# A change to a kernel

A Trainium2 kernel in raw Bass. Each change is traced through the code before it is run; then its result is given, and at the end why.

## The inputs

From the reference program:

~~~python
D_MODEL = 1024
BATCH = 1
SEQ = 512
DEPTH = 1
CHUNK = 64
Q_BLOCK = 128
MIX_WIDTH = D_MODEL
CONV_CH = MIX_WIDTH // 2
CONV_K = 31
N_HEADS = 8
V_HEAD_DIM = (MIX_WIDTH - CONV_CH) // N_HEADS
QK_NOPE_DIM = 64
QK_ROPE_DIM = 32
QK_HEAD_DIM = QK_NOPE_DIM + QK_ROPE_DIM
Q_LORA_RANK = D_MODEL // 4
KV_LORA_RANK = D_MODEL // 8
ROPE_THETA = 10000.0
IN_WIDTH = 2 * CONV_CH + Q_LORA_RANK + KV_LORA_RANK + QK_ROPE_DIM
N_GROUPS = 4
EXPERTS_PER_GROUP = 8
N_EXPERTS = N_GROUPS * EXPERTS_PER_GROUP
TOP_K = 2
D_EXPERT = D_MODEL // 4
EPS = 1e-6
DEPTH_2 = 2
HEAD_DIM = 64
SWA_Q_HEADS = 8
SWA_KV_HEADS = 2
SWA_G = SWA_Q_HEADS // SWA_KV_HEADS
DSA_Q_HEADS = 8
DSA_KV_HEADS = 1
DSA_G = DSA_Q_HEADS // DSA_KV_HEADS
IDX_HEADS = 8
IDX_DIM = 32
TOPK_MAX = 256
WINDOW = 128
BLOCK = 128
PLE_DIM = 256
MIX_WIDTH_2 = (SWA_Q_HEADS + DSA_Q_HEADS) * HEAD_DIM
D_FF = -(-(8 * D_MODEL) // (3 * 256)) * 256
DN_ALPHA = (2 * DEPTH_2) ** 0.25
DN_BETA = (8 * DEPTH_2) ** -0.25
NEG = -1e30
def setup_inputs(seed=0):
    out = dict(first_inputs(seed))
    for name, value in second_inputs(seed + 1).items():
        if name != "x":
            out[name + "_2"] = value
    return out
def setup_inputs(seed=0):
    import zlib
    import numpy as np
    out = dict(_drawn_inputs(seed))
    spreads = {}
    factors = {'b_ada': 4.89,
     'norm_mix': 8.0,
     'conv_b': 8.0,
     'conv_ln_g': 8.0,
     'conv_ln_b': 8.0,
     'q_a_norm': 8.0,
     'kv_a_norm': 8.0,
     'q_norm': 8.0,
     'k_norm': 8.0,
     'norm_ffn': 7.461,
     'b_group': 64.0,
     'b_expert': 8.0,
     'attn_sinks_2': 8.0,
     'idx_k_g_2': 64.0,
     'idx_k_b_2': 64.0}
    for name, (base, spread) in spreads.items():
        noise = np.random.default_rng([zlib.crc32(name.encode()), seed]).standard_normal(out[name].shape)
        drawn = base * np.exp(spread * noise) if base else spread * noise
        out[name] = __import__('jax').numpy.asarray(drawn.astype(out[name].dtype))
    for name, factor in factors.items():
        out[name] = (out[name] * factor).astype(out[name].dtype)
    return out
~~~

## The kernel

This version passes the check below. Parts that the changes do not touch are left out, as marked.

~~~python
from contextlib import ExitStack
import numpy as np
import concourse.bass as bass
from concourse import mybir
P = 128
F32, F32R, BF16, I32 = mybir.dt.float32, mybir.dt.float32r, mybir.dt.bfloat16, mybir.dt.int32
ALU = mybir.AluOpType
ACT = mybir.ActivationFunctionType
AX = mybir.AxisListType.X
S, D = 512, 1024
T, C8 = S // P, D // P
CONV, TAPS = 512, 31
# ... lines 13 to 21 left out
NE = NG * EPG
FE = D // 4
EPS, LN_EPS = 1e-6, 1e-5
NEG = -1e30
HD = 64
FF = 2816
FC = FF // P
PLE = 256
KTOP = 128
LAYERS = 2
# ... lines 32 to 43 stand in the diff
ROUND = 12582912.0
QA, KA, VA, QB, KB, VB, QI, KI, WI = 0, 512, 640, 768, 1280, 1344, 1408, 1664, 1696
IN_CUTS = [(QI, IN2), (QA, KA), (KA, QB), (QB, KB), (KB, QI)]
TURNED = [("qi", 0), ("qi", 1), ("ki", 0), ("qa", 0), ("qa", 1), ("qa", 2), ("qa", 3), ("ka", 0), ("ka", 1),
          ("kb", 0), ("qb", 0), ("qb", 1), ("qb", 2), ("qb", 3)]
WINDOWED = [*range(1, T), 0]
# ... lines 50 to 57 left out
class Banks:
    def __init__(self, before=None):
        self.before = before or [0] * 8
# ... lines 61 to 63 left out
    def take(self, key, bank=None, among=8):
        if bank is None:
            bank = self.next % among
            self.next = bank + 1
        self.where[key] = (bank, self.uses[bank])
        self.uses[bank] += 1
class Chain:
    def __init__(self, eng, sem):
        self.eng, self.sem, self.n = eng, sem, 0
# ... lines 73 to 83 left out
def plan_first():
# ... lines 85 to 99 left out
        for half in range(2):
# ... lines 101 to 113 left out
    for t in range(T):
        b.take(("o", t), bank=6 + t % 2)
# ... lines 116 to 124 left out
        for half in range(2):
# ... lines 126 to 136 left out
def plan_layer(before):
    b = Banks(before)
    for t in range(T):
        for half in range(2):
# ... lines 141 to 159 left out
    for n, (kind, t, h) in enumerate(UNITS):
        if h == 0:
            b.take(("o", kind, t), bank=6 + (n // 8) % 2)
        b.take(("s", kind, t, h), bank=n % 4)
        if n < T - 2:
            b.take(("in", n + 2, 4), bank=7)
        b.take(("pT", kind, t, h), bank=4 + n % 2)
        if n in TURN_AT:
            b.take(TURNED[TURN_AT[n]], bank=7)
# ... lines 169 to 172 left out
        for half in range(2):
# ... lines 174 to 180 left out
        for half in range(2):
            b.take(("pp", t, half))
    for half in range(2):
        b.take(("x1T", T - 1, half))
    for t in range(T):
        for half in range(2):
            b.take(("pg", t, half))
    for t in range(T):
        for half in range(2):
            b.take(("dn", t, half), bank=2 * t + half)
    return b
def split_product(pe, ps, x, w, start, stop):
    xh, xl = x
    wh, wl = w
    pe.matmul(ps, xh, wh, start=start, stop=False)
    pe.matmul(ps, xh, wl, start=False, stop=False)
    return pe.matmul(ps, xl, wh, start=False, stop=stop)
def build(nc, i, out, stop=None):
    ctx = ExitStack()
    with ctx:
        arena = ctx.enter_context(nc.sbuf_tensor("arena", [P, ARENA], F32))
        origin = nc.sbuf_base - 4 * ARENA
        def part(name, off, *shape, dt=F32R):
            ap = nc.alloc_sbuf_tensor_at(name, [P, int(np.prod(shape))], dt, offset=origin + 4 * off)[:]
            if len(shape) == 2:
                return ap.rearrange("p (a b) -> p a b", a=shape[0])
            if len(shape) == 3:
                return ap.rearrange("p (a b c) -> p a b c", a=shape[0], b=shape[1])
            return ap
        def at(off, *shape, dt=F32):
            n = int(np.prod(shape))
            ap = arena[:, off:off + n]
            if dt == BF16:
                ap = arena[:, off:off + n // 2].bitcast(BF16)
            elif dt == I32:
                ap = ap.bitcast(I32)
            if len(shape) == 2:
                return ap.rearrange("p (a b) -> p a b", a=shape[0])
            if len(shape) == 3:
                return ap.rearrange("p (a b c) -> p a b c", a=shape[0], b=shape[1])
            if len(shape) == 4:
                return ap.rearrange("p (a b c d) -> p a b c d", a=shape[0], b=shape[1], c=shape[2])
            return ap
        cursor = [0]
        def new(*shape, dt=F32):
            o = cursor[0]
            n = int(np.prod(shape))
            cursor[0] += (n + 1) // 2 if dt == BF16 else n
            cursor[0] += cursor[0] % 2
            return at(o, *shape, dt=dt)
        def sem(name):
            return ctx.enter_context(nc.semaphore(name))
        bank = [ctx.enter_context(nc.psum_tensor(f"bank{n}", [P, 512], F32)) for n in range(8)]
# ... lines 234 to 250 left out
        first_small = cursor[0]
# ... lines 252 to 276 left out
        end_small, cursor[0] = cursor[0], first_small
# ... lines 278 to 291 left out
        assert cursor[0] <= end_small
        cursor[0] = end_small
        gate_a = new(D)
        gate_f = new(D)
        cursor[0] += -cursor[0] % 8
        X = new(T, D)
        H = new(T, D)
        HT = new(C8, S)
        base = cursor[0]
        rt0 = base
        ada_w = [at(base, C8, 512), at(base + 4096, C8, 512)]
        w_out = at(base, C8, D)
        off = base + 8192
# ... lines 305 to 338 left out
        xtmp = at(off + 1024, 2, 512)
        off += 2048
        assert off <= ARENA, off
        H0 = cursor[0] - C8 * S - T * D
        Q = at(H0, T, NH, QK)
# ... lines 344 to 361 stand in the diff
            ap = at(off, *shape, dt=dt)
            off += int(np.prod(shape))
            assert off <= ARENA, off
            return ap
        L = route(T, NG + NE)
        ramp = route(NE)
        slot0 = route(NE)
        ids_i = route(T, 2, dt=I32)
        ids = route(T, 2)
        gred = route(T, 4)
        geq = route(T, NG)
        gexp = route(T, NG)
        gsel = route(T, NG)
        ML = route(T, NE)
        tmp32 = route(T, NE)
        OH = [route(T, NE) for _ in range(2)]
        MM = route(T, NE)
        wts = route(T, 2)
        ered = route(T, 8)
        rank = route(T, NE)
        cnt = route(NE)
        pre = [route(NE) for _ in range(2)]
        off_e = route(NE)
        win_f = route(T, NE)
        win = route(T * NE + 2, dt=I32)
        rounds_f = route(4)
        rounds = route(2, dt=I32)
        dest_f = route(2, T, 2)
        dest = route(2, T, 2, dt=I32)
# ... lines 391 to 396 stand in the diff
        o = offB
        for a, b in IN_CUTS[1:]:
            w_in2.append(at(o, C8, b - a))
            o += C8 * (b - a)
        assert FC * S <= C8 * rest
# ... lines 402 to 409 left out
        pg_hi = part("w_pg_hi", offB, C8, D)
# ... lines 411 to 415 left out
        gu_lo = [part("gate_up_lo0", offB + C8 * rest, 2, C8, P), part("gate_up_lo1", H0, 2, C8, P)]
        HT_hi = part("ht_hi", H0 + T * D, C8, S)
        a_hi = [part(f"product_hi{n}", H0 + 2 * D + n * S, S) for n in range(2)]
        a_lo = [part(f"product_lo{n}", H0 + 3 * D + n * S, S) for n in range(2)]
        o = offB + C8 * IN2
        w_o2 = at(o, C8, D)
        gu_hi = [part(f"gate_up_hi{n}", o + 4 * D + n * 2 * D, 2, C8, P) for n in range(2)]
        dn_hi1, dn_lo1 = part("down_hi1", o + 4 * D, D), part("down_lo1", o + 5 * D, D)
        lnin_g = at(o, D)
        lnin_b = at(o + D, D)
        gu = [part(f"gate_up_whole{n}", o + n * 2 * D, 2, C8, P, dt=F32) for n in range(2)]
        o += C8 * D
        PJ = at(o, T, IN2)
        HT_lo = part("ht_lo", o, C8, S)
        SF = at(o + C8 * S, 2, S)
        o += T * IN2
        w_pg = part("w_pg_whole", o, C8, D, dt=F32)
        pg_lo = part("w_pg_lo", o, C8, D)
        w_dn = part("down_whole", o, DN_SLOTS, D, dt=F32)
        dn_hi = [part("down_hi0", o + DN_SLOTS * D, D), dn_hi1]
        dn_lo = [part("down_lo0", o + (DN_SLOTS + 1) * D, D), dn_lo1]
# ... lines 437 to 443 left out
        rt = H.rearrange("p t n -> p (t n)").rearrange("p (k n) -> p k n", k=4)
        O2 = at(H0, 2, T, 512)
        PLB = H
        lnG, lnB = gate_a, gate_f
        KD = gate_a.rearrange("p (t g n d) -> p t g n d", t=T, g=2, n=2)
# ... lines 449 to 452 left out
        class Use:
            def __init__(self, banks):
                self.b = banks
            def begin(self, pe, key, i=0):
# ... lines 457 to 459 left out
                return bank[n]
            def full(self, ins, key):
                ins.then_inc(bank_full[self.b.where[key][0]], 1)
            def read(self, eng, key, i=0):
                n, u = self.b.where[key]
                eng.wait_ge(bank_full[n], self.b.before[n] + u + 1 + i * self.b.uses[n])
                return bank[n]
# ... lines 467 to 471 left out
            def all_evacuated(self, eng, keys, i=0):
                last = {self.b.where[key][0]: key for key in sorted(keys, key=lambda k: self.b.where[k][1])}
                for key in last.values():
# ... lines 475 to 528 left out
        s_ediff = sem("expert_difference")
        s_masks = sem("expert_masks")
        s_dest = sem("destinations")
        s_fill = sem("slot_table_filled")
        s_slots = sem("slot_table_scattered")
        s_slotin = sem("slot_table_loaded")
# ... lines 535 to 543 stand in the diff
        m_atc = sem("product_copied")
        m_y = sem("down_done")
        m_ya = sem("down_copied_a")
        m_yb = sem("down_copied_b")
        m_st = [sem(f"rows_stored{n}") for n in range(4)]
        SCATTERED = 32
# ... lines 550 to 601 left out
        def apart(eng):
            eng.sem_inc(s_apart, 1)
# ... lines 604 to 616 left out
        def _(sp):
# ... lines 618 to 630 left out
            sp.dma_start(w_kv, i["w_kv_b"][0]).then_inc(s_wq, 16)
            for j in range(4, 12):
                load_ada(j)
            for n in (10, 11):
                u1.evacuated(sp, ("ada", n))
            sp.dma_start(w_out[:, 0:4], i["w_out"][0, 0:512].rearrange("(m p) n -> p m n", p=P)).then_inc(s_wout, 16)
# ... lines 637 to 651 stand in the diff
            for n in range(4):
                sp.wait_ge(m_st[n], SCATTERED)
            for g in range(2):
                for q in range(T):
# ... lines 656 to 674 stand in the diff
                sp.dma_start(Yin[:, t], expert_rows[2 * t * P:2 * (t + 1) * P].rearrange("(p k) n -> p k n", k=2)).then_inc(s_yin[t], 16)
            sp.wait_ge(b_free, 1)
            sp.dma_start(lnin_g, i["ln_in_g_2"].partition_broadcast(P)).then_inc(s_lnin, 16)
            sp.dma_start(lnin_b, i["ln_in_b_2"].partition_broadcast(P)).then_inc(s_lnin, 16)
            with sp.Fori(0, LAYERS) as l:
                def of(name):
                    return i[name][bass.ds(l, 1)]
# ... lines 682 to 708 left out
                with sp.Fori(0, FC // 2) as it:
                    for s in range(2):
                        sp.wait_ge(f_lo, l * FC + it * 2 + s - 2 + 1 + CREDIT)
                        for k in range(2):
                            sp.dma_start(gu[s][:, k], of("w_gu_2").rearrange("a (p c) (k f n) -> k f (a p) c n", c=C8, k=2, n=P)
                                         [k, bass.ds(it * 2 + s, 1)].rearrange("f p c n -> (f p) c n")).then_inc(d_gu[s], 16)
# ... lines 715 to 729 left out
        small = [
# ... lines 731 to 745 left out
            (gate_a, i["b_ada"][0, 2 * D:3 * D].partition_broadcast(P)),
# ... lines 747 to 751 left out
        def _(pool):
# ... lines 753 to 765 left out
            own.mark(pool.affine_select(ident, ident, [[-1, P]], ALU.not_equal, 1.0, base=0, channel_multiplier=1))
            own.mark(pool.affine_select(before_me, before_me, [[1, P]], ALU.is_gt, 0.0, base=0, channel_multiplier=-1))
            own.mark(pool.memset(chunk_mask[0:CHUNK, CHUNK:P], NEG))
            own.mark(pool.affine_select(own_mask, own_mask, [[-1, P]], ALU.is_ge, NEG, base=0, channel_multiplier=1))
            own.mark(pool.affine_select(prev_mask, prev_mask, [[1, P]], ALU.is_gt, NEG, base=0, channel_multiplier=-1))
# ... lines 771 to 782 left out
            own.mark(pool.iota(ramp, [[-1, NE]], base=NE, channel_multiplier=0, allow_small_or_imprecise_dtypes=True))
            own.mark(pool.iota(slot0, [[S, NE]], base=0, channel_multiplier=0, allow_small_or_imprecise_dtypes=True))
            own.mark(pool.iota(ids, [[2 * P, T], [1, 2]], base=0, channel_multiplier=2, allow_small_or_imprecise_dtypes=True))
            own.mark(pool.memset(slots_f, 1e6))
            own.settle()
            pool.memset(XsT[:, :, 2 * S:], 0.0).then_inc(s_pad, 1)
# ... lines 789 to 794 left out
            for t in range(T):
                for k in range(2):
                    pool.indirect_dma_start(slot_table, bass.IndirectOffsetOnAxis(dest[:, 1, t, k:k + 1], 0),
                                            ids[:, t, k:k + 1], None).then_inc(s_slots, 16)
            for t in range(T):
                for k in range(2):
                    pool.indirect_dma_start(sorted_rows, bass.IndirectOffsetOnAxis(dest[:, 0, t, k:k + 1], 0),
                                            H[:, t], None).then_inc(m_st[t], 16)
            u1.evacuated(pool, ("slots",))
            last_row = pool.to_reg(2 * S - 1)
            n_rounds = pool.value_load(rounds[0:1, 0:1], min_val=1, max_val=ROUNDS)
            with pool.Fori(0, n_rounds) as r:
                with pool.Fori(0, NE // 4) as it:
                    own.restart()
                    for s in range(4):
                        n = r * NE + it * 4 + s
                        pool.wait_ge(m_st[s], SCATTERED + 16 * (r * (NE // 4) + it))
                        own.link(pool.tensor_copy(idx_now[:, s:s + 1], slots_i[:, bass.ds((it * 4 + s) * ROUNDS + r, 1)]))
                        pool.wait_ge(m_ya, n + 1 + M_CREDIT)
                        pool.wait_ge(m_yb, n + 1 + M_CREDIT)
                        apart(pool)
                        pool.indirect_dma_start(expert_rows, bass.IndirectOffsetOnAxis(idx_now[:, s:s + 1], 0), Y[:, s], None,
# ... lines 817 to 825 left out
            with pool.Fori(0, LAYERS) as l:
# ... lines 827 to 836 left out
        def _(act):
# ... lines 838 to 847 left out
            for j in range(4):
                ps = u1.read(act, ("ada", j))
                u1.free(act.copy(mod_row0[:, j * 512:(j + 1) * 512], ps[:]), ("ada", j))
# ... lines 851 to 860 left out
            for t in range(T):
                ps = u1.read(act, ("lat", t))
                u1.free(act.copy(LATB[:, t], ps[:, 0:LAT]), ("lat", t))
# ... lines 864 to 869 left out
            for t in range(T):
                for half in range(2):
                    hs = slice(4 * half, 4 * half + 4)
                    ps = u1.read(act, ("q", t, half))
                    u1.free(act.copy(Q[:, t, hs], ps[:, 0:384].rearrange("p (h d) -> p h d", d=QK)), ("q", t, half))
                    ps = u1.read(act, ("kv", t, half))
                    kv = ps[:].rearrange("p (h d) -> p h d", d=NOPE + VD)
                    own.mark(act.copy(K[:, t, hs, 0:NOPE], kv[:, :, 0:NOPE]))
                    u1.free(act.copy(V[:, t, 256 * half:256 * half + 256].rearrange("p (h d) -> p h d", d=VD),
                                     kv[:, :, NOPE:]), ("kv", t, half))
            for j in range(4, 10):
                ps = u1.read(act, ("ada", j))
                dst = gate_part[:, j - 4] if j < 6 else mod_row1[:, (j - 6) * 512:(j - 5) * 512]
                u1.free(act.copy(dst, ps[:]), ("ada", j))
            act.wait_ge(s_hss, 1)
            act.activation(hr, hss, ACT.Sqrt).then_inc(s_hstd, 1)
            for j in (10, 11):
                ps = u1.read(act, ("ada", j))
                u1.read(act, ("gate_row", j - 6))
                u1.free(act.copy(gate_part[:, j - 10], ps[:]), ("ada", j))
            for h in range(NH):
                ps = u1.read(act, ("qT", h))
                u1.free(act.copy(QT[0:QK, h], ps[0:QK, :]), ("qT", h))
# ... lines 893 to 904 left out
            for j in range(4):
                ps = u1.read(act, ("oT", j))
                u1.free(act.copy(mixT[:, 4 + j], ps[:]), ("oT", j))
# ... lines 908 to 917 left out
            for t in range(T):
                act.wait_ge(s_x1, t + 1)
                act.activation(H[:, t], X[:, t], ACT.Square, accum_out=ss[:, t:t + 1]).then_inc(s_ss2, 1)
            for c in range(0, C8, 2):
                ps = u1.read(act, ("h2T", c))
                u1.free(act.activation(HT[:, c], ps[:], ACT.Identity, bias=mod[:, 2, c:c + 1],
                                       scale=mod[:, 3, c:c + 1]), ("h2T", c))
            act.wait_ge(s_gdiff, 1)
# ... lines 926 to 941 stand in the diff
                act.wait_ge(m_at, n + 1 + M_CREDIT)
                act.wait_ge(m_y, n - 2 + 1 + M_CREDIT)
                act.copy(AT[:, s % 2], bank[2 + s % 2][:, 0:2 * P].rearrange("p (c m) -> p c m", c=2)).then_inc(m_atc, 1)
            def copy_y(n, it, s):
                act.wait_ge(m_y, n + 1 + M_CREDIT)
                act.wait_ge(m_st[s], SCATTERED + 16 * it)
                act.copy(Y[:, s, 512:], bank[5 + 2 * (s % 2)][:]).then_inc(m_yb, 1)
# ... lines 949 to 965 stand in the diff
                act.activation(Yin[:, t, 1], Yin[:, t, 1], ACT.Copy, scale=wts[:, t, 1:2]).then_inc(s_w1, 1)
            act.sem_inc(f_s, CREDIT)
            act.sem_inc(f_hi, CREDIT)
            with act.Fori(0, LAYERS) as l:
                own.restart()
                def take_in(t, j):
                    a, b = IN_CUTS[j]
                    ps = u2.read(act, ("in", t, j), l)
                    u2.free(act.copy(PJ[:, t, a:b], ps[:, 0:b - a]), ("in", t, j))
                def take_turned(key, dst):
                    ps = u2.read(act, key, l)
                    u2.free(act.copy(dst, ps[:]), key)
                def take_tile(kind, t):
                    for half in range(2):
                        ps = u2.read(act, (kind, t, half), l)
                        u2.free(act.copy(HT[:, 4 * half:4 * half + 4, t * P:(t + 1) * P], ps[:].rearrange("p (c m) -> p c m", c=4)),
                                (kind, t, half))
                def split_x1(t):
                    for half in range(2):
                        ps = u2.read(act, ("x1T", t, half), l)
                        y_xhi.inc(act.copy(HT_hi[:, 4 * half:4 * half + 4, t * P:(t + 1) * P], ps[:].rearrange("p (c m) -> p c m", c=4)))
                def gate_up_high(it, s):
                    n = l * FC + it * 2 + s
                    act.wait_ge(d_gu[s], 32 * (l * (FC // 2) + it + 1))
                    act.wait_ge(f_g, n - 2 + 1 + CREDIT)
                    act.copy(gu_hi[s], gu[s]).then_inc(f_hi, 1)
                def ff_silu(it, s):
# ... lines 993 to 995 left out
                    act.activation(SF[:, s], bank[2 * s][:], ACT.Silu).then_inc(f_s, 1)
                def down_high(f):
# ... lines 998 to 1000 left out
                    act.copy(dn_hi[f % 2], w_dn[:, f % DN_SLOTS])
                    act.wait_ge(f_a, l * FC + f + 1 + CREDIT)
                    y_dhi.inc(act.copy(a_hi[f % 2], aT[:, f]))
# ... lines 1004 to 1027 left out
                def take_pt(n):
                    kind, t, h = UNITS[n]
                    w = width(n)
                    if n >= 3:
                        weighted2(act, n - 3, l)
                    ps = u2.read(act, ("pT", kind, t, h), l)
                    u2.free(act.copy(PT2[:, n % 3, 0:w], ps[:, 0:w]), ("pT", kind, t, h))
# ... lines 1035 to 1040 stand in the diff
                    ps = u2.read(act, ("s", kind, t, h), l)
                    u2.free(act.activation(Pr2[:, n % 4, 0:w], ps[:, 0:w], ACT.Exp, bias=nmx2[:, kk, t, h:h + 1],
# ... lines 1043 to 1050 stand in the diff
                    if kind == "a" and h == 7:
                        y_sinkd.wait(act, l, WINDOWED.index(t) + 1)
                        y_sinke.inc(act.activation(es2[:, t], es2[:, t], ACT.Exp))
                for n in range(len(UNITS) - 3, len(UNITS)):
                    take_pt(n)
                for j in range(C8):
# ... lines 1057 to 1060 left out
                for c in range(C8):
                    y_ghi.inc(act.copy(pg_hi[:, c], w_pg[:, c]))
# ... lines 1063 to 1070 left out
                gate_up_high(0, 0)
# ... lines 1072 to 1081 left out
                with act.Fori(0, FC // 2 - 1) as it:
                    gate_up_high(it, 1)
                    ff_silu(it, 0)
                    gate_up_high(it + 1, 0)
                    ff_silu(it, 1)
                gate_up_high(FC // 2 - 1, 1)
# ... lines 1088 to 1095 left out
        def _(dve):
# ... lines 1097 to 1104 left out
            def angles(cos, sin, blk, f0, n):
# ... lines 1106 to 1110 left out
                for part in TWO_PI:
                    own.link(dve.scalar_tensor_tensor(sin, cos, -part, sin, ALU.mult, ALU.add))
# ... lines 1113 to 1124 left out
            for t in range(T):
                dve.tensor_scalar(H[:, t], X[:, t], rstd[:, t:t + 1], None, ALU.mult).then_inc(s_xhat, 1)
# ... lines 1127 to 1175 left out
            for j in (4, 5):
                ps = u1.read(dve, ("gate_row", j))
                g = gate_a[:, (j % 2) * 512:(j % 2 + 1) * 512]
# ... lines 1179 to 1181 left out
            for n, (B, g) in enumerate(((Q, qn_g), (K, kn_g))):
# ... lines 1183 to 1195 left out
                own.mark(dve.tensor_tensor(x1, r[0], r[1], ALU.subtract))
# ... lines 1197 to 1217 left out
            def take_pt(n):
                t, h = divmod(n, NH)
                if n >= 3:
                    weighted(dve, n - 3)
                ps = u1.read(dve, ("pT", t, h))
                u1.free(dve.tensor_copy(PT[:, n % 3, 0:(t + 1) * P], ps[:, 0:(t + 1) * P]), ("pT", t, h))
# ... lines 1224 to 1229 left out
            for n in range(T * NH + 3):
# ... lines 1231 to 1235 left out
                if 2 <= n < T * NH + 2:
                    take_pt(n - 2)
# ... lines 1238 to 1249 left out
            for t in range(T):
                if t:
                    dve.wait_ge(s_x1, t)
                for half in range(2):
                    cs = slice(512 * half, 512 * half + 512)
                    ps = u1.read(dve, ("mix", t, half))
                    u1.free(dve.tensor_tensor(xtmp[:, half], ps[:], gate_a[:, cs], ALU.mult), ("mix", t, half))
                for half in range(2):
                    cs = slice(512 * half, 512 * half + 512)
# ... lines 1259 to 1266 left out
            for t in range(T):
                dve.tensor_scalar(H[:, t], X[:, t], rstd[:, t:t + 1], None, ALU.mult).then_inc(s_xhat2, 1)
# ... lines 1269 to 1289 left out
            dve.tensor_tensor(gexp, GL, wide(ered[:, :, 0], NG), ALU.subtract).then_inc(s_gdiff, 1)
# ... lines 1291 to 1300 left out
            dve.tensor_tensor(ered[:, :, 4], ered[:, :, 2], ered[:, :, 1], ALU.subtract).then_inc(s_ediff, 1)
# ... lines 1302 to 1322 left out
            own.link(dve.tensor_tensor(off_e, pre[k], cnt, ALU.subtract))
# ... lines 1324 to 1330 left out
                own.mark(dve.tensor_scalar(win_f[:, r], off_e, float(r * P), float(2 * S), ALU.add, ALU.min))
                own.mark(dve.tensor_scalar(tmp32[:, r], cnt, float(r * P), None, ALU.is_gt))
            own.settle()
            own.mark(dve.tensor_copy(win[:, 0:T * NE], win_f.rearrange("p t e -> p (t e)")))
            own.mark(dve.memset(win[:, T * NE:], 0))
# ... lines 1336 to 1341 stand in the diff
                for c in range(1, C8, 2):
                    ps = u1.read(dve, ("xsT", g, c))
                    u1.free(dve.tensor_scalar(XsT[:, c, g * S:(g + 1) * S], ps[:], mod[:, 3, c:c + 1], mod[:, 2, c:c + 1],
                                              ALU.mult, ALU.add), ("xsT", g, c))
# ... lines 1346 to 1361 stand in the diff
                dve.tensor_copy(Y[:, s, 0:512], bank[4 + 2 * (s % 2)][:]).then_inc(m_ya, 1)
            n_rounds = dve.value_load(rounds[0:1, 0:1], min_val=1, max_val=ROUNDS)
# ... lines 1364 to 1377 stand in the diff
                for half in range(2):
                    own.mark(dve.bn_stats(bst[:, t, half], X[:, t, 512 * half:512 * half + 512]))
                own.settle()
                return dve.bn_aggr(bag[:, t], bst[:, t])
            def normalise(t, gain, shift, rstd_ready):
                own.link(dve.scalar_tensor_tensor(X[:, t], X[:, t], bag[:, t, 0:1], gain, ALU.subtract, ALU.mult))
                rstd_ready()
                return dve.scalar_tensor_tensor(X[:, t], X[:, t], lrs[:, t:t + 1], shift, ALU.mult, ALU.add)
            for t in range(T):
                dve.wait_ge(s_yin[t], 16)
                dve.wait_ge(s_w1, t + 1)
                own.link(dve.scalar_tensor_tensor(Yin[:, t, 0], Yin[:, t, 0], wts[:, t, 0:1], Yin[:, t, 1], ALU.mult, ALU.add))
                own.link(dve.tensor_tensor(Yin[:, t, 0], Yin[:, t, 0], gate_f, ALU.mult))
                own.link(dve.tensor_tensor(X[:, t], X[:, t], Yin[:, t, 0], ALU.add))
# ... lines 1392 to 1395 left out
            dve.sem_inc(f_a, CREDIT)
            dve.sem_inc(f_lo, CREDIT)
            own.settle()
            with dve.Fori(0, LAYERS) as l:
# ... lines 1400 to 1403 left out
                def rotate(src, dst, cos, sin, heads, half, copies=1):
# ... lines 1405 to 1410 left out
                    for n in range(copies):
                        for k, op, lo in ((0, ALU.subtract, 0), (2, ALU.add, half)):
# ... lines 1413 to 1437 left out
                for t in range(T):
                    own.mark(dve.tensor_scalar(PJ[:, t, KI:KI + IXD], PJ[:, t, KI:KI + IXD], bag[:, t, 0:1], lrs[:, t:t + 1], ALU.subtract, ALU.mult))
# ... lines 1440 to 1518 left out
                def split_x1(t):
                    for half in range(2):
                        ps = u2.read(dve, ("x1T", t, half), l)
                        y_xhi.wait(dve, l, 2 * t + half + 1)
                        place = (slice(None), slice(4 * half, 4 * half + 4), slice(t * P, (t + 1) * P))
                        u2.free(dve.tensor_tensor(HT_lo[place], ps[:].rearrange("p (c m) -> p c m", c=4), HT_hi[place].bitcast(F32), ALU.subtract),
                                ("x1T", t, half))
                def gate_up_low(it, s):
                    dve.wait_ge(f_hi, l * FC + it * 2 + s + 1 + CREDIT)
                    dve.tensor_tensor(gu_lo[s], gu[s], gu_hi[s].bitcast(F32), ALU.subtract).then_inc(f_lo, 1)
                def ff_product(it, s):
                    n = l * FC + it * 2 + s
                    dve.wait_ge(f_s, n + 1 + CREDIT)
                    dst = aT[:, bass.ds(it * 2 + s, 1)].rearrange("p a n -> p (a n)")
                    dve.tensor_tensor(dst, SF[:, s], bank[2 * s + 1][:], ALU.mult).then_inc(f_a, 1)
                def down_low(f):
                    y_dhi.wait(dve, l, f + 1)
                    dve.tensor_tensor(dn_lo[f % 2], w_dn[:, f % DN_SLOTS], dn_hi[f % 2].bitcast(F32), ALU.subtract)
                    y_dlo.inc(dve.tensor_tensor(a_lo[f % 2], aT[:, f], a_hi[f % 2].bitcast(F32), ALU.subtract))
                dve.wait_ge(d_ln1, 32 * (l + 1))
                for t in range(T):
                    for half in range(2):
                        cs = slice(512 * half, 512 * half + 512)
# ... lines 1542 to 1549 left out
                    if t == T - 2:
                        for c in range(C8):
                            y_ghi.wait(dve, l, c + 1)
                            y_glo.inc(dve.tensor_tensor(pg_lo[:, c], w_pg[:, c], pg_hi[:, c].bitcast(F32), ALU.subtract))
                split_x1(T - 1)
                gate_up_low(0, 0)
                n = 0
                for t in range(T):
                    for half in range(2):
                        u2.evacuated(dve, ("pg", t, half), l)
                        cs = slice(512 * half, 512 * half + 512)
# ... lines 1561 to 1566 left out
                with dve.Fori(0, FC // 2 - 1) as it:
                    gate_up_low(it, 1)
                    ff_product(it, 0)
                    gate_up_low(it + 1, 0)
                    ff_product(it, 1)
                gate_up_low(FC // 2 - 1, 1)
# ... lines 1573 to 1579 left out
                dve.sem_inc(a_free, 1)
                own.settle()
                dve.wait_ge(d_ln2, 32 * (l + 1))
                for t in range(T):
                    for half in range(2):
                        cs = slice(512 * half, 512 * half + 512)
# ... lines 1586 to 1592 left out
        def _(pe):
# ... lines 1594 to 1630 left out
            for c in range(C8):
                turn(("hT", c), [H[:, t, c::C8] for t in range(T)])
# ... lines 1633 to 1652 left out
            for t in range(T):
                ts = slice(t * P, (t + 1) * P)
# ... lines 1655 to 1686 left out
            def values(n):
                t, h = divmod(n, NH)
                u1.evacuated(pe, ("pT", t, h))
                ps = u1.begin(pe, ("o", t)) if h == 0 else bank[u1.b.where[("o", t)][0]]
# ... lines 1691 to 1732 left out
            for c in range(C8):
                turn(("h2T", c), [H[:, t, c::C8] for t in range(T)])
            for c in range(C8):
                u1.evacuated(pe, ("h2T", c))
            for t in range(T):
                ps = u1.begin(pe, ("logit", t))
# ... lines 1739 to 1744 stand in the diff
                for k in range(t):
                    pe.matmul(ps[:, t * NE:(t + 1) * NE], ones, MM[:, k], start=k == 0, stop=False)
                pe.matmul(ps[:, t * NE:(t + 1) * NE], before_me, MM[:, t], start=t == 0, stop=True)
            for t in range(T):
                ins = pe.matmul(ps[:, T * NE:T * NE + NE], ones, MM[:, t], start=t == 0, stop=t == T - 1)
            u1.full(ins, ("rank",))
            pe.wait_ge(s_slotin, 16)
            turn(("slots",), [slots_f])
            for g in range(2):
# ... lines 1754 to 1784 stand in the diff
            n_rounds = pe.value_load(rounds[0:1, 0:1], min_val=1, max_val=ROUNDS)
            last = pe.snap(n_rounds * (NE // 4) - 1)
            gate_up(0, 0, 0)
            turn_a(0, 0)
# ... lines 1789 to 1804 stand in the diff
            pe.sem_inc(f_g, CREDIT)
            with pe.Fori(0, LAYERS) as l:
                def turn2(key, pieces):
                    ps = u2.begin(pe, key, l)
                    for n, x in enumerate(pieces):
                        ins = pe.transpose(ps[0:x.shape[-1], n * P:(n + 1) * P], x, ident)
# ... lines 1811 to 1855 left out
                def scores(pair):
# ... lines 1857 to 1871 left out
                    for n in pair:
                        kind, t, h = UNITS[n]
                        w = width(n)
                        ps = bank[b2.where[("s", kind, t, h)][0]]
# ... lines 1876 to 1889 left out
                def values(n):
# ... lines 1891 to 1893 left out
                    ps = u2.begin(pe, ("o", kind, t), l) if h == 0 else bank[b2.where[("o", kind, t)][0]]
# ... lines 1895 to 1943 left out
                for t in range(T):
                    for half in range(2):
                        ps = u2.begin(pe, ("pg", t, half), l)
                        for c in range(C8):
                            ts, cs = slice(t * P, (t + 1) * P), slice(512 * half, 512 * half + 512)
                            ins = split_product(pe, ps[:], (HT_hi[:, c, ts], HT_lo[:, c, ts]), (pg_hi[:, c, cs], pg_lo[:, c, cs]),
# ... lines 1950 to 1953 left out
                with pe.Fori(0, FC // 2) as it:
                    for s in range(2):
# ... lines 1956 to 1958 left out
                        for k in range(2):
                            for c in range(C8):
                                ins = split_product(pe, bank[2 * s + k][:], (gu_hi[s][:, k, c], gu_lo[s][:, k, c]),
# ... lines 1962 to 1964 left out
                pe.sem_inc(b_free, 1)
                for f in range(FC):
                    y_dlo.wait(pe, l, f + 1)
                    for t in range(T):
                        for half in range(2):
                            key = ("dn", t, half)
                            ps = u2.begin(pe, key, l) if f == 0 else bank[b2.where[key][0]]
                            ts, cs = slice(t * P, (t + 1) * P), slice(512 * half, 512 * half + 512)
                            ins = split_product(pe, ps[:], (a_hi[f % 2][:, ts], a_lo[f % 2][:, ts]), (dn_hi[f % 2][:, cs], dn_lo[f % 2][:, cs]),
# ... lines 1974 to 1985 left out
    ins = {k: nc.dram_tensor(k, a.shape, mybir.dt.from_np(a.dtype), kind="ExternalInput").ap() for k, a in arrays.items()}
# ... lines 1987 to 1989 left out
~~~

## The check

Each version is built for the chip and then run in the instruction-level simulator with its race detector on. The run must end, and the outputs must be finite and agree with the reference within bounds. A version can fail by a data race, a semaphore race, a deadlock, NaN or inf, wrong values, a read of memory that it has not written, or a refusal by the build. The simulator fills memory that was never written with NaN and refuses most reads of bytes that still belong to an earlier tile.

## Change 1, to the kernel above

~~~diff
--- before.py
+++ after.py
@@ -32,12 +32,13 @@
 ALPHA = (2 * LAYERS) ** 0.25
 IXH, IXD = 8, 32
 IN2 = 1704
-SLOT = C8 * 2 * FE + 2 * D
+GU, DN = C8 * 2 * FE, 2 * D
 XCOLS = 2 * S + P
 ROUNDS = S // P
 ARENA = 53200
 CREDIT = 4
 M_CREDIT = 8
+D_CREDIT = 32
 THETA = 10000.0
 TWO_PI = [6.28125, 0.0019350051879882812, 3.0199159819567e-07]
 DN_SLOTS = 6
@@ -344,18 +345,18 @@
         rope_t = QT.rearrange("p h n -> p (h n)")[:, 0:4 * T * NH * 16].rearrange("p (k n) -> p k n", k=4)
         O = at(H0, T, NH * VD)
         mixT = HT
-        ring = [at(base + n * SLOT, 2, C8, FE) for n in range(4)]
-        ring_d = [at(base + n * SLOT + C8 * 2 * FE, 2, D) for n in range(4)]
-        stage = [at(base + 3 * SLOT, T, D), H]
-        Yin = at(base + 4 * SLOT, T, 2, D)
-        off = base + 4 * SLOT
+        ring = [part(f"expert_gate_up{n}", base + n * GU, 2, C8, FE, dt=F32) for n in range(4)]
+        ring_lo = [part(f"expert_gate_up_lo{n}", base + n * GU, 2, C8, FE) for n in range(4)]
+        ring_d = [at(base + 4 * GU + n * DN, 2, D) for n in range(2)]
+        ring_hi = [part(f"expert_gate_up_hi{n}", base + 4 * GU + 2 * DN + n * (GU // 2), 2, C8 // 2, FE) for n in range(2)]
+        stage = [at(base + 3 * GU, T, D), H]
+        off = base + 5 * GU + 2 * DN
+        Yin = at(off, T, 2, D)
         XsT = at(off, C8, XCOLS)
         off += C8 * XCOLS
-        XW = [at(cursor[0] - C8 * S + n * C8 * P, C8, P) for n in range(2)]
-        off2 = cursor[0] - C8 * S + 2 * C8 * P
-        SG = at(off2, 2, FE)
-        A = at(off2 + 2 * FE, 2, FE)
-        AT = at(off2 + 4 * FE, 2, 2, P)
+        XW_hi = [part(f"window_hi{n}", H0 + T * D + 2 * n * C8 * P, C8, P) for n in range(2)]
+        XW_lo = [part(f"window_lo{n}", H0 + T * D + (2 * n + 1) * C8 * P, C8, P) for n in range(2)]
+        AT = gate_a[:, 0:4 * P].rearrange("p (s c m) -> p s c m", s=2, c=2)
         Y = at(H0, 4, D)
         def route(*shape, dt=F32):
             nonlocal off
@@ -391,6 +392,8 @@
         slots_f = route(P)
         slots_i = route(P, dt=I32)
         idx_now = route(4, dt=I32)
+        SG = route(2, FE)
+        A = route(2, FE)
         offB = base
         rest = IN2 - (IN2 - QI)
         w_in2 = [at(offB + C8 * rest, C8, IN2 - QI)]
@@ -535,9 +538,13 @@
         s_stage = [sem("sorted_rows0"), sem("sorted_rows1")]
         s_rounds = sem("rounds_known")
         s_pad = sem("xs_pad")
-        s_w = [sem(f"expert_weights{n}") for n in range(4)]
-        m_xw = sem("window_copied")
-        m_gu = sem("gate_up_done")
+        s_gu = [sem(f"expert_gate_up_loaded{n}") for n in range(4)]
+        s_dn = [sem(f"expert_down_loaded{n}") for n in range(2)]
+        m_xh = sem("window_high")
+        m_xw = sem("window_split")
+        m_whi = sem("expert_high_parts")
+        m_wlo = sem("expert_low_parts")
+        m_half = sem("gate_up_halves_done")
         m_silu = sem("silu_done")
         m_a = sem("product_done")
         m_at = sem("product_transposed")
@@ -637,15 +644,18 @@
             sp.dma_start(w_out[:, 4:8], i["w_out"][0, 512:1024].rearrange("(m p) n -> p m n", p=P)).then_inc(s_wout, 16)
             sp.dma_start(w_route[:, :, 0:NG], i["w_group"][0].rearrange("(p c) n -> p c n", c=C8)).then_inc(s_wout, 16)
             sp.dma_start(w_route[:, :, NG:], i["w_expert"][0].rearrange("(p c) n -> p c n", c=C8)).then_inc(s_wout, 16)
-            def load_expert(n, s):
+            def load_gate_up(n, s):
                 for k, w in enumerate(("w_gate_e", "w_up_e")):
-                    sp.dma_start(ring[s][:, k], i[w][0][bass.ds(n, 1)].rearrange("a (p c) n -> (a p) c n", c=C8)).then_inc(s_w[s], 16)
-                sp.dma_start(ring_d[s], i["w_down_e"][0][bass.ds(n, 1)].rearrange("a (p c) n -> (a p) c n", c=2)).then_inc(s_w[s], 16)
+                    sp.dma_start(ring[s][:, k], i[w][0][bass.ds(n, 1)].rearrange("a (p c) n -> (a p) c n", c=C8)).then_inc(s_gu[s], 16)
+            def load_down(n, s):
+                sp.dma_start(ring_d[s], i["w_down_e"][0][bass.ds(n, 1)].rearrange("a (p c) n -> (a p) c n", c=2)).then_inc(s_dn[s], 16)
             u1.read(sp, ("oT", 0))
-            load_expert(2, 2)
+            load_gate_up(2, 2)
+            load_down(0, 0)
+            load_down(1, 1)
             u1.read(sp, ("mix", T - 1, 1))
-            load_expert(0, 0)
-            load_expert(1, 1)
+            load_gate_up(0, 0)
+            load_gate_up(1, 1)
             sp.wait_ge(s_x1, T)
             sp.wait_ge(s_slots, 16 * (2 * T))
             sp.dma_start(slots_f, slot_table.rearrange("(q p) o -> q (p o)", p=P)).then_inc(s_slotin, 16)
@@ -656,19 +666,27 @@
                     sp.dma_start(stage[g][:, q], sorted_rows[(T * g + q) * P:(T * g + q + 1) * P]).then_inc(s_stage[g], 16)
             for c in range(C8):
                 u1.evacuated(sp, ("xsT", 0, c))
-            load_expert(3, 3)
+            load_gate_up(3, 3)
+            def refill(n, e, d, s):
+                sp.wait_ge(m_half, 2 * (n - 4) + 2 + 2 * M_CREDIT)
+                load_gate_up(e, s)
+                sp.wait_ge(m_y, n - 4 + 1 + M_CREDIT)
+                load_down(d, s % 2)
             with sp.Fori(1, NE // 4) as it:
                 for s in range(4):
-                    sp.wait_ge(m_y, it * 4 + s - 4 + 1 + M_CREDIT)
-                    load_expert(it * 4 + s, s)
+                    refill(it * 4 + s, it * 4 + s, it * 4 + s - 2, s)
             sp.wait_ge(s_rounds, 1)
             n_rounds = sp.value_load(rounds[0:1, 0:1], min_val=1, max_val=ROUNDS)
             with sp.If(n_rounds > 1):
                 with sp.Fori(1, n_rounds) as r:
-                    with sp.Fori(0, NE // 4) as it:
+                    for s in range(4):
+                        refill(r * NE + s, s, (s - 2) % NE, s)
+                    with sp.Fori(1, NE // 4) as it:
                         for s in range(4):
-                            sp.wait_ge(m_y, r * NE + it * 4 + s - 4 + 1 + M_CREDIT)
-                            load_expert(it * 4 + s, s)
+                            refill(r * NE + it * 4 + s, it * 4 + s, it * 4 + s - 2, s)
+            for s in range(2):
+                sp.wait_ge(m_y, n_rounds * NE - 4 + s + 1 + M_CREDIT)
+                load_down(NE - 2 + s, s)
             for n in range(4):
                 sp.wait_ge(m_st[n], SCATTERED + 16 * (NE // 4) * n_rounds)
             for t in range(T):
@@ -926,16 +944,23 @@
             act.activation(gexp, gexp, ACT.Exp).then_inc(s_gexp, 1)
             act.wait_ge(s_ediff, 1)
             act.activation(ered[:, :, 4], ered[:, :, 4], ACT.Exp).then_inc(s_eexp, 1)
+            def gate_up_high(n, it, s, half):
+                act.wait_ge(s_gu[s], 32 * (it + 1))
+                act.wait_ge(m_half, 2 * (n - 1) + half + 1 + 2 * M_CREDIT)
+                act.copy(ring_hi[half], ring[s][:, :, 4 * half:4 * half + 4]).then_inc(m_whi, 1)
+            act.sem_inc(m_silu, M_CREDIT)
+            act.sem_inc(m_atc, M_CREDIT)
+            act.sem_inc(m_yb, M_CREDIT)
+            act.sem_inc(m_whi, 2 * M_CREDIT)
+            for half in range(2):
+                gate_up_high(0, 0, 0, half)
             for g in range(2):
                 for c in range(0, C8, 2):
                     ps = u1.read(act, ("xsT", g, c))
                     u1.free(act.activation(XsT[:, c, g * S:(g + 1) * S], ps[:], ACT.Identity, bias=mod[:, 2, c:c + 1],
                                            scale=mod[:, 3, c:c + 1]), ("xsT", g, c))
-            act.sem_inc(m_silu, M_CREDIT)
-            act.sem_inc(m_atc, M_CREDIT)
-            act.sem_inc(m_yb, M_CREDIT)
             def silu(n, s):
-                act.wait_ge(m_gu, n + 1 + M_CREDIT)
+                act.wait_ge(m_half, 2 * n + 2 + 2 * M_CREDIT)
                 act.wait_ge(m_a, n - 2 + 1 + M_CREDIT)
                 act.activation(SG[:, s % 2], bank[s % 2][:, 0:FE], ACT.Silu).then_inc(m_silu, 1)
             def copy_at(n, s):
@@ -949,17 +974,24 @@
             act.wait_ge(s_rounds, 1)
             n_rounds = act.value_load(rounds[0:1, 0:1], min_val=1, max_val=ROUNDS)
             last = act.snap(n_rounds * (NE // 4) - 1)
+            gate_up_high(1, 0, 1, 0)
             silu(0, 0)
+            gate_up_high(1, 0, 1, 1)
             copy_at(0, 0)
+            def step(n, g, s, ahead):
+                g2, s2 = (g, s + 2) if s < 2 else (g + 1, s - 2)
+                if ahead:
+                    gate_up_high(n + 2, g2, s2, 0)
+                silu(n + 1, (s + 1) % 4)
+                if ahead:
+                    gate_up_high(n + 2, g2, s2, 1)
+                copy_y(n, g, s)
+                copy_at(n + 1, (s + 1) % 4)
             with act.Fori(0, last) as g:
                 for s in range(4):
-                    silu(g * 4 + s + 1, (s + 1) % 4)
-                    copy_y(g * 4 + s, g, s)
-                    copy_at(g * 4 + s + 1, (s + 1) % 4)
+                    step(g * 4 + s, g, s, True)
             for s in range(3):
-                silu(last * 4 + s + 1, s + 1)
-                copy_y(last * 4 + s, last, s)
-                copy_at(last * 4 + s + 1, s + 1)
+                step(last * 4 + s, last, s, s < 2)
             copy_y(last * 4 + 3, last, 3)
             for t in range(T):
                 act.wait_ge(s_yin[t], 16)
@@ -1035,6 +1067,8 @@
                 for n, (kind, t, h) in enumerate(UNITS):
                     w = width(n)
                     kk = 0 if kind == "a" else 1
+                    if n >= 3:
+                        take_pt(n - 3)
                     y_neg.wait(act, l, n + 1)
                     if n >= 4:
                         u2.evacuated(act, ("pT",) + UNITS[n - 4], l)
@@ -1043,8 +1077,6 @@
                                            scale=HD ** -0.5, accum_out=ls2[:, kk, t, h:h + 1]), ("s", kind, t, h))
                     if n < T - 2:
                         take_in(n + 2, 4)
-                    if n >= 3:
-                        take_pt(n - 3)
                     if n in TURN_AT:
                         key = TURNED[TURN_AT[n]]
                         take_turned(key, turned[key])
@@ -1336,6 +1368,13 @@
             own.link(dve.tensor_reduce(rounds_f, tmp32, AX, ALU.max))
             own.link(dve.tensor_reduce(ered[:, 0, 6:7], rounds_f, AX, ALU.add))
             dve.tensor_copy(rounds[:, 0:1], ered[:, 0, 6:7]).then_inc(s_rounds, 1)
+            def gate_up_low(n, s, half):
+                dve.wait_ge(m_whi, 2 * n + half + 1 + 2 * M_CREDIT)
+                c4 = slice(4 * half, 4 * half + 4)
+                dve.tensor_tensor(ring_lo[s][:, :, c4], ring[s][:, :, c4], ring_hi[half].bitcast(F32), ALU.subtract).then_inc(m_wlo, 1)
+            dve.sem_inc(m_wlo, 2 * M_CREDIT)
+            for half in range(2):
+                gate_up_low(0, 0, half)
             ps = u1.read(dve, ("slots",))
             u1.free(dve.tensor_copy(slots_i, ps[:, 0:P]), ("slots",))
             for g in range(2):
@@ -1346,16 +1385,18 @@
             dve.sem_inc(m_a, M_CREDIT)
             dve.sem_inc(m_ya, M_CREDIT)
             dve.sem_inc(m_xw, M_CREDIT)
+            dve.sem_inc(m_xh, M_CREDIT)
             u1.all_evacuated(dve, [("xsT", g, c) for g in range(2) for c in range(C8)])
             dve.wait_ge(s_pad, 1)
             def window(e, s):
                 w0 = dve.value_load(win[0:1, bass.ds(e, 1)], min_val=0, max_val=2 * S)
-                dve.tensor_copy(XW[s % 2], XsT[:, :, bass.ds(w0, P)]).then_inc(m_xw, 1)
+                dve.tensor_copy(XW_hi[s % 2], XsT[:, :, bass.ds(w0, P)]).then_inc(m_xh, 1)
+                dve.wait_ge(m_xh, e + 1 + M_CREDIT)
+                dve.tensor_tensor(XW_lo[s % 2], XsT[:, :, bass.ds(w0, P)], XW_hi[s % 2].bitcast(F32), ALU.subtract).then_inc(m_xw, 1)
             def product(n, s):
                 dve.wait_ge(m_silu, n + 1 + M_CREDIT)
                 dve.wait_ge(m_at, n - 2 + 1 + M_CREDIT)
                 dve.tensor_tensor(A[:, s % 2], SG[:, s % 2], bank[s % 2][:, FE:], ALU.mult).then_inc(m_a, 1)
-                window(n + 2, s)
             def copy_ya(n, it, s):
                 dve.wait_ge(m_y, n + 1 + M_CREDIT)
                 dve.wait_ge(m_st[s], SCATTERED + 16 * it)
@@ -1364,14 +1405,23 @@
             last = dve.snap(n_rounds * (NE // 4) - 1)
             window(0, 0)
             window(1, 1)
+            gate_up_low(1, 1, 0)
             product(0, 0)
+            gate_up_low(1, 1, 1)
+            window(2, 0)
+            def step(n, g, s, ahead):
+                if ahead:
+                    gate_up_low(n + 2, (s + 2) % 4, 0)
+                product(n + 1, (s + 1) % 4)
+                if ahead:
+                    gate_up_low(n + 2, (s + 2) % 4, 1)
+                window(n + 3, s + 1)
+                copy_ya(n, g, s)
             with dve.Fori(0, last) as g:
                 for s in range(4):
-                    product(g * 4 + s + 1, (s + 1) % 4)
-                    copy_ya(g * 4 + s, g, s)
+                    step(g * 4 + s, g, s, True)
             for s in range(3):
-                product(last * 4 + s + 1, s + 1)
-                copy_ya(last * 4 + s, last, s)
+                step(last * 4 + s, last, s, s < 2)
             copy_ya(last * 4 + 3, last, 3)
             own.settle()
             def stats(t):
@@ -1739,6 +1789,11 @@
                 for c in range(C8):
                     ins = pe.matmul(ps[:, 0:NG + NE], HT[:, c, t * P:(t + 1) * P], w_route[:, c], start=c == 0, stop=c == C8 - 1)
                 u1.full(ins, ("logit", t))
+            pe.sem_inc(m_half, 2 * M_CREDIT)
+            pe.sem_inc(m_at, M_CREDIT)
+            pe.sem_inc(m_y, M_CREDIT)
+            for x in s_dn:
+                pe.sem_inc(x, D_CREDIT)
             pe.wait_ge(s_masks, 1)
             ps = u1.begin(pe, ("rank",))
             for t in range(T):
@@ -1754,31 +1809,32 @@
                 pe.wait_ge(s_stage[g], 16 * T)
                 for c in range(C8):
                     turn(("xsT", g, c), [stage[g][:, q, c::C8] for q in range(T)])
-            for x in (m_gu, m_at, m_y):
-                pe.sem_inc(x, M_CREDIT)
             for g in range(2):
                 for c in range(C8):
                     u1.evacuated(pe, ("xsT", g, c))
             def gate_up(n, it, s):
                 pe.wait_ge(m_xw, n + 1 + M_CREDIT)
-                pe.wait_ge(s_w[s], 48 * (it + 1))
                 pe.wait_ge(m_a, n - 2 + 1 + M_CREDIT)
-                for c in range(C8):
-                    ins = pe.matmul(bank[s % 2][:], XW[s % 2][:, c], ring[s][:, :, c], start=c == 0, stop=c == C8 - 1)
-                ins.then_inc(m_gu, 1)
+                for half in range(2):
+                    pe.wait_ge(m_wlo, 2 * n + half + 1 + 2 * M_CREDIT)
+                    for c in range(4 * half, 4 * half + 4):
+                        ins = split_product(pe, bank[s % 2][:], (XW_hi[s % 2][:, c], XW_lo[s % 2][:, c]),
+                                            (ring_hi[half][:, :, c % 4], ring_lo[s][:, :, c]), c == 0, c == C8 - 1)
+                    ins.then_inc(m_half, 1)
             def turn_a(n, s):
                 pe.wait_ge(m_a, n + 1 + M_CREDIT)
                 pe.wait_ge(m_atc, n - 2 + 1 + M_CREDIT)
                 for c in range(2):
                     ins = pe.transpose(bank[2 + s % 2][:, c * P:(c + 1) * P], A[:, s % 2, c::2], ident)
                 ins.then_inc(m_at, 1)
-            def down(n, s):
+            def down(n, it, s):
                 pe.wait_ge(m_atc, n + 1 + M_CREDIT)
+                pe.wait_ge(s_dn[s % 2], 16 * (2 * it + s // 2 + 1) + D_CREDIT)
                 pe.wait_ge(m_ya, n - 2 + 1 + M_CREDIT)
                 pe.wait_ge(m_yb, n - 2 + 1 + M_CREDIT)
                 for half in range(2):
                     for c in range(2):
-                        ins = pe.matmul(bank[4 + 2 * (s % 2) + half][:], AT[:, s % 2, c], ring_d[s][:, c, 512 * half:512 * half + 512],
+                        ins = pe.matmul(bank[4 + 2 * (s % 2) + half][:], AT[:, s % 2, c], ring_d[s % 2][:, c, 512 * half:512 * half + 512],
                                         start=c == 0, stop=c == 1)
                 ins.then_inc(m_y, 1)
             pe.wait_ge(s_rounds, 1)
@@ -1789,16 +1845,16 @@
             with pe.Fori(0, last) as g:
                 for s in range(3):
                     gate_up(g * 4 + s + 1, g, s + 1)
-                    down(g * 4 + s, s)
+                    down(g * 4 + s, g, s)
                     turn_a(g * 4 + s + 1, s + 1)
                 gate_up(g * 4 + 4, g + 1, 0)
-                down(g * 4 + 3, 3)
+                down(g * 4 + 3, g, 3)
                 turn_a(g * 4 + 4, 0)
             for s in range(3):
                 gate_up(last * 4 + s + 1, last, s + 1)
-                down(last * 4 + s, s)
+                down(last * 4 + s, last, s)
                 turn_a(last * 4 + s + 1, s + 1)
-            down(last * 4 + 3, 3)
+            down(last * 4 + 3, last, 3)
             pe.wait_ge(m_y, n_rounds * NE + M_CREDIT)
             pe.sem_inc(b_free, 1)
             pe.sem_inc(a_free, 1)
~~~

### Trace

1. The hunks in order.
 - Constants: `SLOT` becomes `GU = 4096` and `DN = 2048` floats; `D_CREDIT = 32` is new.
 - Layout: four `ring`, four `ring_lo` on the same bytes, two `ring_d`, two `ring_hi`; `stage[0]` moves; `XW` splits into `XW_hi`/`XW_lo`; `AT` goes into `gate_a`; `SG` and `A` become `route` buffers.
 - Semaphores: `s_gu`, `s_dn`, `m_xh`, `m_whi`, `m_wlo`, `m_half` replace `s_w` and `m_gu`.
 - SP: separate gate/up and down loads, `refill`, two final down loads.
 - ACT: `gate_up_high`, credits moved up, `step`. In the layers, `take_pt(n - 3)` moves before the exp.
 - DVE: `gate_up_low`, two-part `window`, `step`.
 - PE: credits moved up, `split_product` in `gate_up`, new waits in `down`.

2. Layout relative to `base`.
 - `ring[n]` covers 4096n..4096n+4096, ending at 16384.
 - `ring_d` covers 16384..20480. `ring_hi` starts at 16384+4096 = 20480, with 2048 each, and ends at 24576.
 - `off = base + 5*4096 + 2*2048 = base + 24576`, which equals the old 4*6144. `XsT` and `Yin` therefore do not move.
 - `stage[0]` is 12288..16384, exactly slot 3, and `load_gate_up(3, 3)` still follows the evacuations of `("xsT", 0, c)`.

3. Does the space end inside `ARENA`? The listed routes up to `idx_now` sum to 1780 floats, and `SG` and `A` add 1024, so the end is base+33792+2804 = base+36596. The later `dn_lo0` ends at base+21824+6816+8192 = base+36832, which the passing kernel already uses. The new end is 236 floats (944 bytes) lower.

4. Do the windows fit? `XW_hi[0]`, `XW_lo[0]`, `XW_hi[1]`, `XW_lo[1]` take 1024 each from `H0 + T*D`, filling `HT` (4096) exactly. The last `HT` reads are the logit matmuls; the windows follow all `xsT` evacuations, and those transposes come later on PE. `Y` is 4096 floats in `H`, below them.

5. Is `gate_a` free for `AT`? Its last reader is the `mix` multiply, before `s_x1`; ACT waits for `s_x1` up to T before the experts. Afterwards `KD` and `lnG` reuse it. SP passes `sp.wait_ge(b_free, 1)` first, and PE raises that after `m_y` reaches `n_rounds * NE + M_CREDIT`. DVE has passed `copy_ya(last * 4 + 3, ...)`, which waits for the final `m_y`. No overlap with `AT` reads remains.

6. Early loads. `load_gate_up(2, 2)` now writes 8192..12288 and the down loads write 16384..20480 after `("oT", 0)`. Formerly 8192..12288 was loaded after the last `mix`, and 18432..20480 later still. The buffers of lines 305 to 338 are left out, so what is live there cannot be read. `w_out` ends at 8192, and slots 0 and 1 still wait for the last mix product. No printed line shows a conflict; this remains a risk.

7. High parts. `gate_up_high(0, 0, 0, half)` waits for `s_gu[0] >= 32`, both DMAs at their full 16, and `m_half >= 15` or `16`, covered by PE's credit of 16 raised after the logits. Expert 1 half 0 waits for `m_half >= 17`, meaning expert 0 half 0 is consumed. Has DVE also finished reading `ring_hi[0]`? PE's half 0 waited for `m_wlo >= 17`, which DVE raises on completing that read, so it is ordered.

8. Low parts in place. `gate_up_low` waits for `m_whi >= 2n+half+1+16`, so ACT has read that half before it is overwritten; ACT's other half is at disjoint `c`. The subtraction uses identical source and destination bytes. SP refills a slot only after `m_half >= 2(n-4)+2+16`, when PE has used both halves. The operands are [P,2,4,256] on all sides, and each matmul moves [P,2,256] = 512 columns, one bank.

9. Start by hand.
 - DVE: windows 0 and 1, then `low(1,0)`, which needs `m_whi` 19.
 - PE: `gate_up(0)` needs `m_wlo` 17 and 18, both given earlier.
 - ACT: `high(1,0)` at `m_half` 17 gives 19; `silu(0)` at 18; `high(1,1)` at 18.
 - DVE: `product(0)`, `low(1,1)` at 20, `window(2,0)`.
 - PE: `turn_a(0)`, `gate_up(1)`, `down(0)`.
 - ACT: `copy_at(0)`, then `high(2,0)` at 19, which `gate_up(1)` half 0 supplies.
 No cycle appears.

10. A middle trip, n=6 (g=1, s=2). ACT calls `high(8, 2, 0)` with `s_gu[0] >= 96`: loads of 0, 4 and 8. `refill(8)` needs `gate_up(4)` done and, from `refill(7)`, `m_y` for expert 3; PE reaches `down(5)` before. On the last trip `ahead` holds for s=0,1 and prepares last*4+2 and +3; `m_whi` and `m_wlo` receive two increments per expert.

11. Does `window` overwrite in use? `window(n+3)` shares parity with n+1, and `product(n+1)` waited for `silu(n+1)`, itself after `m_half >= 2(n+1)+2+16`. The hi part is waited for through `m_xh >= e+1+8` before the subtraction, closing the same-engine read-after-write. The maximum index is 31*4+5 = 129, inside the 130 columns of `win`.

12. Down loads. Slot s%2 of expert n=4g+s is its load number 2g+s//2+1, matching `16 * (2 * it + s // 2 + 1) + D_CREDIT`. `refill(n)` loads n-2 after `m_y` shows n-4 done. At a round change `(s - 2) % NE` gives 30, 31, 0, 1. The final pair loads 30 and 31. Can other increments meet the wait? PE's 32 precedes its own waits, and the next DMA on that slot starts only after the use of the former one, so the count names one load.

13. PSUM and the tail. `gate_up(n)` waits for `m_a` of n-2 before writing its bank, and starts with `c == 0` only. ACT reads after both halves. `SG` and `A` keep their `m_a` and `m_at` waits. `Yin` over `XsT` waits for the scatters, which follow `copy_ya`, itself after the last window on DVE.

14. The moved `take_pt(n - 3)`. Its relative order with `take_in` does not change, since that runs only for n<2, and `take_turned` still follows. It is swapped only with `y_neg`, the evacuation wait and exp of n. The transpose of n-3 needs exp n-3. A cycle needs PE to demand exp n before that transpose; score n+4, in the same bank, would be such a demand. PE's loop order is left out, but score lookahead of seven units is not shown. `Pr2[n % 4]` still has its `evacuated` wait.

15. Weighing. Every printed protocol closes. The riskiest new access is the in-place `ring_lo` write beside ACT's read and PE's use, closed by `dve.wait_ge(m_whi, 2 * n + half + 1 + 2 * M_CREDIT)`. What remains is the unseen life of 8192..12288 and 18432..20480 at the early loads, and the unseen PE order in the layers. The forecast is a pass.

Verdict before the run: it passes the check (chance of passing: 75 in 100).

### Result

The version passed the check. It also gave the right result on a Trainium2 chip.

## Why change 1 passed

A near version deadlocked:

~~~text
DeadlockException: Deadlock detected!
simulate(): machine quiescent with 25 timeline(s) still parked — deadlock:
  core 0 I-1426: parked on SemWait { wait: SyncWait { sync_type: semaphore, id: 180, ant_name: Some("gate_up_halves_done"), wait_mode: sem_ge_imm, wait_value: Some(15), wait_reg: None }, receive_overhead_ns: 8 }
  core 0 I-151: parked on SemWait { wait: SyncWait { sync_type: semaphore, id: 112, ant_name: Some("bank_free4"), wait_mode: sem_ge_imm, wait_value: Some(23), wait_reg: None }, receive_overhead_ns: 0 }
[cut]
~~~

From that version to this one:

~~~diff
--- before.py
+++ after.py
@@ -39,4 +39,5 @@
 CREDIT = 4
 M_CREDIT = 8
+D_CREDIT = 32
 THETA = 10000.0
 TWO_PI = [6.28125, 0.0019350051879882812, 3.0199159819567e-07]
@@ -1789,4 +1790,9 @@
                     ins = pe.matmul(ps[:, 0:NG + NE], HT[:, c, t * P:(t + 1) * P], w_route[:, c], start=c == 0, stop=c == C8 - 1)
                 u1.full(ins, ("logit", t))
+            pe.sem_inc(m_half, 2 * M_CREDIT)
+            pe.sem_inc(m_at, M_CREDIT)
+            pe.sem_inc(m_y, M_CREDIT)
+            for x in s_dn:
+                pe.sem_inc(x, D_CREDIT)
             pe.wait_ge(s_masks, 1)
             ps = u1.begin(pe, ("rank",))
@@ -1804,6 +1810,4 @@
                 for c in range(C8):
                     turn(("xsT", g, c), [stage[g][:, q, c::C8] for q in range(T)])
-            for x in (m_half, m_half, m_at, m_y):
-                pe.sem_inc(x, M_CREDIT)
             for g in range(2):
                 for c in range(C8):
@@ -1826,5 +1830,5 @@
             def down(n, it, s):
                 pe.wait_ge(m_atc, n + 1 + M_CREDIT)
-                pe.wait_ge(s_dn[s % 2], 16 * (2 * it + s // 2 + 1))
+                pe.wait_ge(s_dn[s % 2], 16 * (2 * it + s // 2 + 1) + D_CREDIT)
                 pe.wait_ge(m_ya, n - 2 + 1 + M_CREDIT)
                 pe.wait_ge(m_yb, n - 2 + 1 + M_CREDIT)
~~~

The easiest break was the start. ACT now runs `gate_up_high(0, 0, 0, half)` before its loop over `("xsT", g, c)`. The first call waits for `m_half` at 2*(0-1)+0+1+16 = 15, the second for 16, before any expert has been multiplied. Only PE's credit can meet these waits. `pe.sem_inc(m_half, 2 * M_CREDIT)` after the logits, before PE waits for the masks and turns the staged rows, gives 16.

In the near version that credit stood in `for x in (m_half, m_half, m_at, m_y)`, after PE's `turn(("xsT", g, c), ...)`. Those transposes reuse PSUM banks, and ACT frees the even `c` only after its high copies. The message fits: I-1426 is parked on "gate_up_halves_done" at 15, which is ACT's first call. I-151 is parked on "bank_free4" at 23, a waiter for an `xsT` bank; the message names no engine. ACT waited for PE's credit, and PE, at the bank of `("xsT", 0, 7)`, for DVE's evacuation of `("slots",)`. DVE's `gate_up_low(0, 0, half)` stands before that evacuation and waits for `m_whi`, which ACT's high copy raises.

The deciding rule comes from the code: a credit must be raised before its engine waits, directly or through another engine, for work that the credited engine does after its own wait. `D_CREDIT` adds 32 to both the count and the wait of `s_dn`; the message does not tie it to the deadlock.

The trace in hindsight. The forecast was right. Step 7 decided it: it computed 15 and 16 and placed PE's credit "after the logits". It did not test that place against the `xsT` transposes, so the cycle of the near version was closed only indirectly. The recount gives 1780 route floats, a 944-byte margin, index 129, `m_half` 17 to 19 and `s_gu[0]` 96. Steps 6 and 14 rested on left-out lines; the pass settles both for the checker, and the correct chip result agrees.

To carry over. When a credited wait is moved ahead of an engine's PSUM evacuations, check that the crediting engine raises the credit before it waits for those same evacuations.
